# A change to a kernel

A Trainium2 kernel in raw Bass. Each change is traced through the code before it is run; then its result is given, and at the end why.

## The inputs

From the reference program:

~~~python
D_MODEL = 1024
BATCH = 1
SEQ = 256
DEPTH = 2
DEC_BATCH = 1
DEC_SEQ = 256
PAST_LEN = 128
GLA_HEADS = 4
GLA_DK = 64
GLA_DV = 128
GLA_KW = GLA_HEADS * GLA_DK
GLA_WIDTH = GLA_HEADS * GLA_DV
GLA_GATE_RANK = 16
GLA_GATE_TEMP = 16.0
GLA_CHUNK = 64
HY_WIDTH = D_MODEL - GLA_WIDTH
HY_ORDER = 2
HY_DIRS = 2
HY_SHORT = 3
HY_BANDS = 8
HY_EMB = 1 + 2 * HY_BANDS
HY_FFN = 64
HY_N_FILT = HY_ORDER * HY_DIRS * HY_WIDTH
HY_FAST_DECAY = 0.3
HY_SLOW_DECAY = 1.5
HY_DECAY_TARGET = 1e-2
D_FF = -(-8 * D_MODEL // (3 * 256)) * 256
NORM_EPS = 1e-6
IN_SIZES = (GLA_KW, GLA_KW, GLA_WIDTH, GLA_WIDTH, 2 * GLA_GATE_RANK, (HY_ORDER + 1) * HY_WIDTH)
IN_WIDTH = sum(IN_SIZES)
kernel_name = "hybrid_gla_hyena_encoder"
_drawn_inputs = setup_inputs
def setup_inputs(seed: int = 0) -> dict:
    key = jax.random.key(seed)
    keys = jax.random.split(key, 26)
    def nrm(i, shape, scale):
        return scale * jax.random.normal(keys[i], shape, jnp.float32)
    L = DEPTH
    return {
        'x_prompt': nrm(0, (BATCH, SEQ, D_MODEL), 1.0),
        'x_sample': nrm(1, (DEC_BATCH, DEC_SEQ, D_MODEL), 1.0),
        'norm_mix': 1.0 + nrm(2, (L, D_MODEL), 0.02),
        'w_in': nrm(3, (L, D_MODEL, IN_WIDTH), D_MODEL ** -0.5),
        'gla_wg_f': nrm(4, (L, GLA_GATE_RANK, GLA_KW), GLA_GATE_RANK ** -0.5),
        'gla_bg_f': nrm(5, (L, GLA_KW), 0.1),
        'gla_wg_b': nrm(6, (L, GLA_GATE_RANK, GLA_KW), GLA_GATE_RANK ** -0.5),
        'gla_bg_b': nrm(7, (L, GLA_KW), 0.1),
        'gla_norm': 1.0 + nrm(8, (L, GLA_DV), 0.02),
        'hy_conv_w': nrm(9, (L, HY_SHORT, (HY_ORDER + 1) * HY_WIDTH), 0.5),
        'hy_conv_b': nrm(10, (L, (HY_ORDER + 1) * HY_WIDTH), 0.02),
        'hy_w1': nrm(11, (L, HY_EMB, HY_FFN), HY_EMB ** -0.5),
        'hy_b1': nrm(12, (L, HY_FFN), 0.1),
        'hy_freq1': 1.0 + nrm(13, (L, HY_FFN), 0.02),
        'hy_w2': nrm(14, (L, HY_FFN, HY_FFN), HY_FFN ** -0.5),
        'hy_b2': nrm(15, (L, HY_FFN), 0.1),
        'hy_freq2': 1.0 + nrm(16, (L, HY_FFN), 0.02),
        'hy_w3': nrm(17, (L, HY_FFN, HY_N_FILT), 0.01),
        'hy_skip': nrm(18, (L, HY_ORDER, HY_WIDTH), 0.1),
        'hy_norm': 1.0 + nrm(19, (L, HY_WIDTH), 0.02),
        'w_out': nrm(20, (L, D_MODEL, D_MODEL), D_MODEL ** -0.5),
        'norm_ffn': 1.0 + nrm(21, (L, D_MODEL), 0.02),
        'w_gate': nrm(22, (L, D_MODEL, D_FF), D_MODEL ** -0.5),
        'w_up': nrm(23, (L, D_MODEL, D_FF), D_MODEL ** -0.5),
        'w_down': nrm(24, (L, D_FF, D_MODEL), D_FF ** -0.5),
        'norm_final': 1.0 + nrm(25, (D_MODEL,), 0.02),
    }
def setup_inputs(seed=0):
    import zlib
    import numpy as np
    out = dict(_drawn_inputs(seed))
    spreads = {}
    factors = {'gla_bg_f': 3.488,
     'gla_bg_b': 3.5,
     'gla_norm': 5.228,
     'hy_freq1': 3.156,
     'hy_freq2': 2.682,
     'hy_norm': 2.991,
     'norm_ffn': 2.913,
     'norm_final': 2.812}
    for name, (base, spread) in spreads.items():
        noise = np.random.default_rng([zlib.crc32(name.encode()), seed]).standard_normal(out[name].shape)
        drawn = base * np.exp(spread * noise) if base else spread * noise
        out[name] = jnp.asarray(drawn.astype(out[name].dtype))
    for name, factor in factors.items():
        out[name] = (out[name] * factor).astype(out[name].dtype)
    return out
~~~

## The kernel

This version passes the check below. Parts that the changes do not touch are left out, as marked.

~~~python
import math
from contextlib import ExitStack
import numpy as np
import concourse.bass as bass
from concourse import mybir
F32 = mybir.dt.float32
F32R = mybir.dt.float32r
U8 = mybir.dt.uint8
ALU = mybir.AluOpType
ACT = mybir.ActivationFunctionType
P = 128
D_MODEL, SEQ, NSEQ, DEPTH = 1024, 256, 2, 2
TOK = SEQ * NSEQ
HEADS, DK, DV, RANK, TEMP = 4, 64, 128, 16, 16.0
HY, ORDERS = 512, 2
EMB, FFN_HY = 17, 64
# ... lines 17 to 21 left out
TT = TOK // P
HALF = D_MODEL // 2
U_GLR = 0
U_OUT = 25
U_FFN = U_OUT + KT
U_DOWN = U_FFN + 2 * FT
UNITS = U_DOWN + FT
RING, RAW = 3, 2
KINDS = (("glr", 0), ("q", 0), ("q", 1), ("k", 0), ("k", 1), ("v", 0), ("hv", 0), ("hv", 1), ("hv", 2), ("hv", 3),
         ("v", 1), ("x1", 0), ("x1", 1), ("x1", 2), ("x1", 3), ("v", 2), ("v", 3),
         ("x2", 0), ("x2", 1), ("x2", 2), ("x2", 3), ("r", 0), ("r", 1), ("r", 2), ("r", 3))
BRANCH = {"hv": 0, "x1": CT, "x2": 2 * CT}
EVACS = [sum(k in ("v", "r") for k, _ in KINDS[:t + 1]) for t in range(U_OUT)]
CONVS = [sum(k in BRANCH for k, _ in KINDS[:t + 1]) for t in range(U_OUT)]
GROUP = 3
OUT_BANKS = ((2, 3), (4, 5), (0, 1), (6, 7))
DOWN_BANKS = ((6, 7), (0, 1), (2, 3), (4, 5))
START_BANKS = ((0, 1), (2, 3), (6, 7), (4, 5))
# ... lines 40 to 45 stand in the diff
LA, LC = 2, 4
V_AT = {(7, 0): 0, (11, 1): 1, (16, 0): 2, (17, 0): 3}
T_AT = {(10, 0): 0, (12, 0): 1, (16, 1): 2, (19, 1): 3}
D_AT = {(10, 1): 0, (11, 0): 1, (15, 0): 2, (15, 1): 3, (18, 1): 4, (19, 0): 5, (21, 0): 6, (21, 1): 7}
B_AT = {(13, 0): 0, (14, 1): 1, (17, 1): 2, (18, 0): 3, (20, 0): 4, (20, 1): 5, (22, 1): 6, (23, 0): 7}
W3_AT = {(5, 0): (0, 0), (5, 1): (0, 1), (7, 1): (1, 0), (8, 0): (1, 1)}
S_AT = ({(6, 0): (0, 2), (6, 1): (2, 4), (8, 1): (4, 6), (9, 0): (6, 8)},
        {(0, 1): (0, 2), (1, 1): (2, 4), (2, 1): (4, 6), (3, 1): (6, 8)})
C_CW = 0
C_CB = C_CW + 3 * 12
C_GN = C_CB + 12
C_BG = C_GN + 1
C_HN = C_BG + HEADS
C_B1 = C_HN + CT
C_F1 = C_B1 + 1
C_B2 = C_F1 + 1
C_F2 = C_B2 + 1
C_Z = C_F2 + 1
C_MISC = C_Z + HEADS * P
# ... lines 65 to 71 left out
K_DFT = K_FEAT + SEQ
K_INV = K_DFT + 4 * 2 * P
K_WIN = K_INV + 4 * SEQ
# ... lines 75 to 83 left out
PLACE = {g: i for i, g in enumerate(RINGED)}
class Signal:
    def __init__(self, sem, per_layer):
        self.sem, self.per_layer = sem, per_layer
    def at(self, L, n):
        return L * self.per_layer + n
class Steps:
    def __init__(self, sem):
        self.sem, self.n = sem, 0
# ... lines 93 to 95 left out
def build(nc, x_d, units_d, par_d, cst_d, mask_d, gain_d, y_d):
    with ExitStack() as ctx:
        base = (nc.sbuf_base + 63) // 64 * 64
        place = [base]
        def sb(name, cols, dt=F32, at=None):
            size = cols * (1 if dt == U8 else 4)
            off = at
            if at is None:
                off = place[0]
                place[0] += (size + 31) // 32 * 32
            return nc.alloc_sbuf_tensor_at(name, [P, cols], dt, offset=off)
        def sem(name):
            return ctx.enter_context(nc.semaphore(name))
        x = sb("x", TT * D_MODEL)[:, :].rearrange("p (t d) -> p t d", t=TT)
        h_hi = sb("h_hi", KT * TOK, F32R)[:, :].rearrange("p (k t) -> p k t", k=KT)
        h_lo = sb("h_lo", KT * TOK, F32R)[:, :].rearrange("p (k t) -> p k t", k=KT)
        w_raw = sb("w_raw", RAW * 1024)[:, :].rearrange("p (r c) -> p r c", r=RAW)
# ... lines 113 to 119 stand in the diff
        gain_at = place[0]
        gain = sb("gain", D_MODEL)
        ss = sb("ss", 2 * TT)
        rs = sb("rs", 2 * TT)
        ones = sb("ones", P)
        oss = sb("oss", HEADS * TT)
        u_tok = sb("u_tok", 2 * HY, at=xs_at)[:, :].rearrange("p (t c) -> p t c", t=2)
        prod = sb("prod", 2 * HY, at=xs_at + 8 * HY)[:, :].rearrange("p (r c) -> p r c", r=2)
        sq = sb("sq", 2 * D_MODEL, at=xs_at)[:, :].rearrange("p (s c t) -> p s c t", s=NSEQ, c=CT)
        sg = sb("sg", 2 * TOK, at=xs_at)[:, :].rearrange("p (r t) -> p r t", r=2)
        hid = sb("hid", 2 * TOK, at=xs_at + 8 * TOK)[:, :].rearrange("p (r t) -> p r t", r=2)
        mix = place[0]
        g12 = sb("g12", 2 * HEADS * TOK)
        g1 = g12[:, 0:HEADS * TOK].rearrange("p (h t) -> p h t", h=HEADS)
        g2 = g12[:, HEADS * TOK:2 * HEADS * TOK].rearrange("p (h t) -> p h t", h=HEADS)
        w_aside = sb("w_aside", 4 * 1024, F32R, at=mix)[:, :].rearrange("p (r v c) -> p r v c", r=2, v=2)
        cum_at = place[0]
        cum = sb("cum", HEADS * TOK)[:, :].rearrange("p (h t) -> p h t", h=HEADS)
# ... lines 138 to 144 stand in the diff
        kf = sb("kf", ORDERS * COMPS * HY)[:, :].rearrange("p (o f c) -> p o f c", o=ORDERS, f=COMPS)
        u_at = place[0]
        u = sb("u", 12 * TOK)[:, :].rearrange("p (c t) -> p c t", c=12)
        spec_at = place[0]
        spec = sb("spec", COMPS * HY)[:, :].rearrange("p (f c) -> p f c", f=COMPS)
        assert place[0] <= nc.sbuf_usable_end, (place[0], nc.sbuf_usable_end)
        hid_hi = sb("hid_hi", FT * TOK, F32R, at=mix)[:, :].rearrange("p (f t) -> p f t", f=FT)
        hid_lo = sb("hid_lo", FT * TOK, F32R, at=mix + 4 * FT * TOK)[:, :].rearrange("p (f t) -> p f t", f=FT)
        net_at = u_at + 8 * 4 * TOK
        assert mix + 8 * FT * TOK <= net_at
        ab = [t.rearrange("p (t k) c -> p t k c", t=2) for t in (spec, u[:, 8:12])]
        arg = sb("arg", SEQ, at=net_at)
        turn = sb("turn", SEQ, at=net_at + 4 * SEQ)
        hid1 = sb("hid1", SEQ, at=net_at + 8 * SEQ)
        hid_a = sb("hid_a", SEQ, at=gain_at)
        hid_b = sb("hid_b", SEQ, at=gain_at + 4 * SEQ)
        glr_t = sb("glr_t", TOK, at=ring_at + 16 * TOK)
        zlog = u[:, 0:HEADS]
        zneg = v_tok.rearrange("p h t c -> p h (t c)")
        silu_r = kf[:, 0]
        rstd = kf[:, 1, 0]
        mg_hi = sb("mg_hi", HEADS * TOK, F32R, at=cum_at)[:, :].rearrange("p (k t) -> p k t", k=HEADS)
        mg_lo = sb("mg_lo", HEADS * TOK, F32R, at=cum_at + 4 * HEADS * TOK)[:, :].rearrange("p (k t) -> p k t", k=HEADS)
# ... lines 168 to 174 stand in the diff
        feat = cst[0:EMB, K_FEAT:K_FEAT + SEQ]
        skip_sel = cst[:, K_ID + SKIP_ROW:K_ID + SKIP_ROW + P]
        dft = cst[:, K_DFT:K_INV].rearrange("p (f k c) -> p f k c", f=COMPS, k=2)
        inv = cst[:, K_INV:K_WIN].rearrange("p (f t) -> p f t", f=4)
        win = cst[:, K_WIN:N_CST].rearrange("p (t c) -> p t c", t=2)
        ps = ctx.enter_context(nc.psum_tensor("ps", [P, 8, TOK], F32))
        def w_tile(g, part):
            r = aside(g)
            return (w_hi, w_lo)[part][:, PLACE[g] % RING] if r is None else w_aside[:, r, part]
        def net_bank(L, n):
            return 6 + n if L == 0 else n
        def w3_bank(L, n):
            return 6 + n % 2 if L == 0 else FREE_BANKS[n]
        def norm_banks(b):
            return START_BANKS if b == 0 else OUT_BANKS if b % 2 else DOWN_BANKS
        s_x = [sem(f"s_x{tt}") for tt in range(TT)]
# ... lines 191 to 227 left out
        kfc = Signal(sem("s_kfc"), 8)
        zp = Signal(sem("s_zp"), 4)
        zabs = Signal(sem("s_zabs"), 4)
        zln = Signal(sem("s_zln"), 4)
        zmin = Signal(sem("s_zmin"), 4)
        scan = Signal(sem("s_scan"), 4)
        btd = Signal(sem("s_btd"), 4)
        qk = Signal(sem("s_qk"), 4)
        evac = Signal(sem("s_evac"), 8)
        mid = Signal(sem("s_mid"), 12)
        conv = Signal(sem("s_conv"), 12)
        expo = Signal(sem("s_expo"), 32)
        fact = Signal(sem("s_fact"), 32)
        xld = Signal(sem("s_xld"), 32)
        pair = Signal(sem("s_pair"), 16)
        cross = Signal(sem("s_cross"), 4)
        big = Signal(sem("s_big"), 4)
        put = Signal(sem("s_put"), 40)
        vtp = Signal(sem("s_vtp"), 4)
        vtc = Signal(sem("s_vtc"), 4)
        op_ = Signal(sem("s_op"), 4)
        oc = Signal(sem("s_oc"), 4)
        utp = Signal(sem("s_utp"), 8)
        utc = Signal(sem("s_utc"), 8)
        ufp = Signal(sem("s_ufp"), 8)
        prd = Signal(sem("s_prd"), 8)
        yfd = Signal(sem("s_yfd"), 8)
        invp = Signal(sem("s_invp"), 8)
        gated = Signal(sem("s_gated"), 8)
        gate = Signal(sem("s_gate"), FT)
        hidn = Signal(sem("s_hidn"), FT)
        hhi = Signal(sem("s_hhi"), FT)
        hlo = Signal(sem("s_hlo"), FT)
        dve = Steps(sem("s_dve"))
# ... lines 262 to 267 stand in the diff
            return t.rearrange("p (n e s) -> p n e s", e=2, s=s)
        def half(n):
            return slice(HALF * n, HALF * n + HALF)
        def tok(tt):
            return slice(P * tt, P * tt + P)
        block = ctx.enter_context(nc.Block())
        @block.sync
        def _(sp):
            def load_unit(g):
                if g >= RAW:
                    sp.wait_ge(s_lo, g - RAW + 1)
                sp.dma_start(w_raw[:, g % RAW], units_d[g]).then_inc(s_raw[g % RAW], 16)
            for tt in range(TT):
                sp.dma_start(x[:, tt], x_d[tt]).then_inc(s_x[tt], 16)
                if tt == 0:
                    sp.dma_start(cst[:, 0:K_DFT], cst_d[:, 0:K_DFT]).then_inc(s_id, 16)
                    sp.dma_start(gain[:, :], gain_d[0]).then_inc(s_gain, 16)
            for L in range(DEPTH):
                for n in range(UNITS):
# ... lines 287 to 289 left out
                    if L == 0 and n == 1:
                        sp.dma_start(mask_f, mask_d).then_inc(s_mask, 16)
# ... lines 292 to 309 left out
        def _(act):
            def hi_unit(g):
# ... lines 312 to 321 left out
                nc.scalar.activation(w_tile(g, 0), w_raw[:, g % RAW], ACT.Copy).then_inc(s_hi, 1)
# ... lines 323 to 337 left out
            def x_round(b, tt):
                for n in range(2):
                    act.wait_ge(xt.sem, xt.at(b, 2 * tt + n + 1))
                    nc.scalar.activation(h_hi[:, 4 * n:4 * n + 4, tok(tt)],
                                         ps[:, norm_banks(b)[tt][n], :].rearrange("p (k t) -> p k t", k=4),
                                         ACT.Copy).then_inc(xhi.sem, 1)
# ... lines 344 to 364 left out
            def round_tile(L, n):
                act.wait_ge(normed.sem, normed.at(L, n + 1))
                dst, src = (mg_hi[:, n], silu_r[:, n]) if n < HEADS else (mh_hi[:, n - HEADS], u[:, 8 + n - HEADS])
                nc.scalar.activation(dst, src, ACT.Copy).then_inc(ahi.sem, 1)
            def sine_of(L, n, dst, rows):
                act.wait_ge(turned.sem, turned.at(L, n + 1))
                nc.scalar.activation(dst[0:rows, :], arg[0:rows, :], ACT.Sin).then_inc(sine.sem, 1)
            def filter_copy(L, a, b):
                for n in range(a, b):
                    act.wait_ge(kfp.sem, kfp.at(L, n + 1))
                    nc.scalar.activation(kf[:, n // COMPS, n % COMPS], ps[:, 6 + n % 2, :], ACT.Copy)\
                        .then_inc(kfc.sem, 1)
            def gate_logs(L):
                for h in range(HEADS):
# ... lines 379 to 381 left out
                for h in range(HEADS):
                    act.wait_ge(zabs.sem, zabs.at(L, h + 1))
                    a = acs.next()
                    nc.scalar.activation(zlog[:, h], zlog[:, h], ACT.Exp, scale=-1.0).then_inc(acs.sem, 1)
                for h in range(HEADS):
                    act.wait_ge(acs.sem, a - (HEADS - 1 - h))
                    nc.scalar.activation(zlog[:, h], zlog[:, h], ACT.Ln, bias=1.0).then_inc(zln.sem, 1)
            def shift_sums(L, h):
                act.wait_ge(scan.sem, scan.at(L, h + 1))
                b, c = (t[:, h].rearrange("p (s t) -> p s t", s=NSEQ) for t in (bt, cum))
                nc.scalar.activation(b[0:DK], c[0:DK], ACT.Copy)
                nc.scalar.activation(b[DK:P, :, 1:SEQ], c[DK:P, :, 0:SEQ - 1], ACT.Copy).then_inc(btd.sem, 1)
            def evacuate(L, t):
# ... lines 395 to 399 left out
                if kind == "glr":
                    nc.scalar.activation(glr_t[:, :], b, ACT.Copy).then_inc(glrt.sem, 1)
                elif kind == "v":
                    nc.scalar.activation(u[:, 8 + i], b, ACT.Copy).then_inc(evac.sem, 1)
# ... lines 404 to 407 left out
                else:
                    c = BRANCH[kind] + i
                    if kind == "hv":
                        act.wait_ge(scan.sem, scan.at(L, HEADS))
                    if kind == "x2":
                        act.wait_ge(vtp.sem, vtp.at(L, HEADS))
                    nc.scalar.activation(u[:, c], b, ACT.Identity, bias=par[:, C_CB + c:C_CB + c + 1],
                                         scale=par[:, C_CW + 12 + c:C_CW + 13 + c]).then_inc(mid.sem, 1)
            def factors(L, slot):
                hp = step_at(slot - 4)
                if hp:
                    for l in STEPS[hp[1]]:
                        n = lvl(hp[0], l)
                        act.wait_ge(expo.sem, expo.at(L, n + 1))
                        nc.scalar.activation(ring[:, n % FACT], ring[:, n % FACT], ACT.Exp,
                                             scale=1.0 / TEMP).then_inc(fact.sem, 1)
            def cross_level(L, h):
# ... lines 425 to 443 stand in the diff
                if h == 0:
                    act.wait_ge(scan.sem, scan.at(L, HEADS))
                nc.scalar.activation(v_tok[:, h].rearrange("p t c -> p (t c)"), ps[:, 6 + h % 2, :],
                                     ACT.Copy).then_inc(vtc.sem, 1)
            def o_copy(L, h):
                act.wait_ge(op_.sem, op_.at(L, h + 1))
                nc.scalar.activation(v_tok[:, h].rearrange("p t c -> p (t c)"), ps[:, LA, :], ACT.Copy)\
                    .then_inc(oc.sem, 1)
                nc.scalar.activation(ps[:, LA, :], ps[:, LA, :], ACT.Square).then_inc(osq.sem, 1)
            def turn_copy(L, i):
                for t in range(2):
                    act.wait_ge(utp.sem, utp.at(L, 2 * i + t + 1))
                    nc.scalar.activation(u_tok[:, t], ps[:, 6 + t, :], ACT.Copy).then_inc(utc.sem, 1)
            def hyena_square(L, s):
                if s == 0:
                    act.wait_ge(gated.sem, gated.at(L, 6))
# ... lines 460 to 463 left out
                nc.scalar.activation(sq[:, s], u[:, 8:12, SEQ * s:SEQ * s + SEQ], ACT.Square).then_inc(sqd.sem, 1)
            norm(0, 0)
            for L in range(DEPTH):
                for slot in range(U_OUT):
# ... lines 468 to 477 left out
                    for h in range(HEADS):
# ... lines 479 to 489 left out
                    if slot == 24:
                        hyena_square(L, 1)
                        round_tile(L, 0)
                        round_tile(L, 1)
                    if (slot, 0) in V_AT:
                        v_copy(L, V_AT[slot, 0])
                    if (slot, 0) in T_AT:
                        turn_copy(L, T_AT[slot, 0])
                    if slot == 1:
                        gate_logs(L)
                    if slot in (2, 3):
                        shift_sums(L, slot - 2)
                    if L == 0 and slot == 3:
                        sine_of(L, 1, hid_a, P)
                    if slot in (6, 7):
                        shift_sums(L, slot - 4)
                    if L == 0 and (slot, 0) in S_AT[L]:
                        filter_copy(L, *S_AT[L][slot, 0])
                    evacuate(L, slot)
                    if L and (slot, 1) in S_AT[L]:
                        filter_copy(L, *S_AT[L][slot, 1])
                round_tile(L, 2)
                round_tile(L, 3)
                hi_unit(L * UNITS + U_OUT + 2)
                hi_unit(L * UNITS + U_OUT + 3)
                act.wait_ge(hy_inv.sem, hy_inv.at(L, 1))
                nc.scalar.activation(rstd, rstd, ACT.Sqrt).then_inc(hy_rms.sem, 1)
                round_tile(L, 4)
                round_tile(L, 5)
                hi_unit(L * UNITS + U_OUT + 4)
                round_tile(L, 6)
                round_tile(L, 7)
                for k in range(5, KT):
                    hi_unit(L * UNITS + U_OUT + k)
                b, nxt = 2 * L + 1, L * UNITS + U_FFN
                norm(b, nxt)
                for f in range(FT):
# ... lines 527 to 534 left out
                    nc.scalar.activation(hid_hi[:, f], hid[:, f % 2], ACT.Copy).then_inc(hhi.sem, 1)
# ... lines 536 to 550 left out
        def _(pool):
# ... lines 552 to 557 left out
            def rest_tile(L, n):
                pool.wait_ge(ahi.sem, ahi.at(L, n + 1))
                if n < HEADS:
                    lo, src, hi = mg_lo[:, n], silu_r[:, n], mg_hi[:, n]
                else:
                    lo, src, hi = mh_lo[:, n - HEADS], u[:, 8 + n - HEADS], mh_hi[:, n - HEADS]
                nc.gpsimd.tensor_tensor(lo, src, hi.bitcast(F32), ALU.subtract).then_inc(alo.sem, 1)
            def exponents(L, slot):
# ... lines 566 to 571 left out
                for l in STEPS[p]:
                    s, n = LEVELS[l], lvl(h, l)
                    if n >= FACT:
                        old_h, old_l = divmod(n - FACT, len(LEVELS))
                        pool.wait_ge(pair.sem, pair.at(L, 4 * old_h + STEP_OF[old_l] + 1))
                    elif l == 4:
                        pool.wait_ge(zp.sem, zp.at(L, HEADS))
                    d, b = split(ring[:, n % FACT], s), split(bt[:, h], s)
                    m = cum[:, h, s - 1:TOK:2 * s].unsqueeze(2).to_broadcast([P, TOK // (2 * s), s])
# ... lines 581 to 591 left out
            for L in range(DEPTH):
# ... lines 593 to 599 left out
                for h in range(HEADS):
# ... lines 601 to 620 left out
        def _(v):
# ... lines 622 to 660 left out
            def x_rest(b, tt, n):
                v.wait_ge(xhi.sem, xhi.at(b, 2 * tt + n + 1))
                nc.vector.tensor_tensor(h_lo[:, 4 * n:4 * n + 4, tok(tt)],
                                        ps[:, norm_banks(b)[tt][n], :].rearrange("p (k t) -> p k t", k=4),
                                        h_hi[:, 4 * n:4 * n + 4, tok(tt)].bitcast(F32),
# ... lines 666 to 688 left out
            def reduce_turn(L, n, rows, bank, b, f):
                t = arg[0:rows, :]
                k = turn[0:rows, :]
# ... lines 692 to 695 left out
                nc.vector.tensor_scalar(t, ps[0:rows, bank, 0:SEQ], par[0:rows, b:b + 1], par[0:rows, f:f + 1],
# ... lines 697 to 725 left out
            def gate_parts(L):
                for h in range(HEADS):
# ... lines 728 to 730 left out
                nc.vector.memset(bt.rearrange("p h (s t) -> p (h s) t", s=NSEQ)[DK:P, :, 0:1], 0.0)
            def evacuate(L, t):
# ... lines 733 to 735 left out
                scale, fwd, bwd = (DK ** -0.5, g2, g1) if kind == "q" else (1.0, g1, g2)
                for n in range(2):
                    h = 2 * i + n
                    rows = slice(DK * n, DK * n + DK)
                    nc.vector.tensor_scalar(fwd[0:DK, h], b[rows], scale, None, ALU.mult)
                    last = nc.vector.tensor_scalar(bwd[DK:P, h], b[rows], scale, None, ALU.mult)
                last.then_inc(qk.sem, 1)
            def gate_sums(L, h):
                v.wait_ge(zln.sem, zln.at(L, h + 1))
                v.wait_ge(zmin.sem, zmin.at(L, h + 1))
                for s in range(NSEQ):
                    cols = slice(SEQ * s, SEQ * s + SEQ)
                    last = nc.vector.tensor_tensor_scan(cum[:, h, cols], zneg[:, h, cols], zlog[:, h, cols],
                                                        0.0, ALU.add, ALU.subtract)
                last.then_inc(scan.sem, 1)
            def scaled(L, slot):
# ... lines 752 to 755 left out
                if p == 0:
                    v.wait_ge(qk.sem, qk.at(L, 3 + h // 2))
                for l in STEPS[p]:
                    s, n = LEVELS[l], lvl(h, l)
                    v.wait_ge(fact.sem, fact.at(L, n + 1))
                    f = split(ring[:, n % FACT], s)
                    nc.vector.tensor_tensor(f[:, :, 0], split(g1[:, h], s)[:, :, 0], f[:, :, 0], ALU.mult)
                    nc.vector.tensor_tensor(f[:, :, 1], split(g2[:, h], s)[:, :, 1], f[:, :, 1], ALU.mult)\
                        .then_inc(xld.sem, 1)
            def put_levels(L, slot):
                hp = step_at(slot - 5)
                if not hp or hp[1] == 0:
                    return
                h, p = hp
                v.wait_ge(pair.sem, pair.at(L, 4 * h + p + 1))
# ... lines 771 to 784 stand in the diff
                kind, i = KINDS[t]
                if kind not in BRANCH:
                    return
                c = BRANCH[kind] + i
                b = ps[:, t % 2, :].rearrange("p (s t) -> p s t", s=NSEQ)
                v.wait_ge(mid.sem, mid.at(L, CONVS[t]))
                a = dve.next()
                nc.vector.scalar_tensor_tensor(out=u_seq[:, c, :, 1:SEQ], in0=b[:, :, 0:SEQ - 1],
                                               scalar=par[:, C_CW + c:C_CW + c + 1], in1=u_seq[:, c, :, 1:SEQ],
                                               op0=ALU.mult, op1=ALU.add).then_inc(dve.sem, 1)
                v.wait_ge(dve.sem, a)
                nc.vector.scalar_tensor_tensor(out=u_seq[:, c, :, 0:SEQ - 1], in0=b[:, :, 1:SEQ],
                                               scalar=par[:, C_CW + 24 + c:C_CW + 25 + c],
                                               in1=u_seq[:, c, :, 0:SEQ - 1],
                                               op0=ALU.mult, op1=ALU.add).then_inc(conv.sem, 1)
# ... lines 800 to 810 left out
            def gating(L, n):
# ... lines 812 to 814 left out
                z = u[:, 4 * (o + 1) + 2 * b:4 * (o + 1) + 2 * b + 2, SEQ * s:SEQ * s + SEQ]
                nc.vector.tensor_tensor(z, ps[:, 6 + b, :].rearrange("p (c t) -> p c t", c=2), z, ALU.mult)\
                    .then_inc(gated.sem, 1)
            def o_sum(L, h):
                v.wait_ge(osq.sem, osq.at(L, h + 1))
                nc.vector.tensor_reduce(oss[:, TT * h:TT * h + TT], ps[:, LA, :].rearrange("p (t c) -> p t c", t=TT),
                                        mybir.AxisListType.X, ALU.add).then_inc(osum.sem, 1)
            def o_gate(L, h):
                v.wait_ge(otp.sem, otp.at(L, h + 1))
                v.wait_ge(evac.sem, evac.at(L, EVACS[U_OUT - HEADS + h]))
# ... lines 825 to 828 left out
            nc.vector.tensor_copy(mask.rearrange("p l d c -> p (l d c)"), mask_f).then_inc(s_pre0, 1)
            v.wait_ge(s_pre0, 1)
            v.wait_ge(s_par, 16)
            for L in range(DEPTH):
                for slot in range(U_OUT):
# ... lines 834 to 861 left out
                    for h in range(HEADS):
                        if slot == 4 * h + 9:
                            o_sum(L, h)
                    if slot == 21:
                        v.wait_ge(osum.sem, osum.at(L, HEADS))
                        nc.vector.tensor_scalar(oss[:, :], oss[:, :], 1.0 / DV, EPS, ALU.mult, ALU.add)\
                            .then_inc(o_ms.sem, 1)
                    if slot == 22:
# ... lines 870 to 873 left out
                        for h in range(HEADS):
                            nc.vector.tensor_tensor(
                                v_tok[:, h], v_tok[:, h],
                                oss[:, TT * h:TT * h + TT].unsqueeze(2).to_broadcast([P, TT, DV]),
# ... lines 878 to 923 left out
        def _(pe):
# ... lines 925 to 929 left out
            def rows(banks, g, act_hi, act_lo, start, stop):
# ... lines 931 to 937 left out
            def first_unit(b, g, bank, n):
                pe.wait_ge(s_lo, g + 1)
                cols = slice(SEQ * n, SEQ * n + SEQ)
                for k in range(KT):
# ... lines 942 to 944 left out
                    last = passes(ps[:, bank, cols], g, k, h_hi[:, k, cols], h_lo[:, k, cols], k == 0, k == KT - 1)
# ... lines 946 to 957 left out
            def net_one(L):
                pe.wait_ge(s_par, 16 * (L + 1))
                nc.tensor.matmul(ps[0:FFN_HY, net_bank(L, 0), 0:SEQ], par[0:EMB, C_W1:C_W1 + FFN_HY], feat, start=True,
                                 stop=True).then_inc(net.sem, 1)
            def net_two(L):
                pe.wait_ge(sine.sem, sine.at(L, 1))
                nc.tensor.matmul(ps[:, net_bank(L, 1), 0:SEQ], par[0:FFN_HY, C_W2:C_W2 + P], hid1[0:FFN_HY, :],
# ... lines 965 to 989 left out
                        pe.wait_ge(kfc.sem, kfc.at(L, n - 1))
                    for t in range(2):
                        last = nc.tensor.matmul(ps[:, 6 + n % 2, :], dft[:, n % COMPS, t], ab[n // COMPS][:, t, n % 2],
                                                start=t == 0, stop=t == 1)
                    last.then_inc(kfp.sem, 1)
            def low_rank_gates(L):
                for h in range(HEADS):
                    if h == 0:
                        pe.wait_ge(glrt.sem, glrt.at(L, 1))
                    nc.tensor.matmul(ps[:, 2 + h, :], par[:, C_Z + P * h:C_Z + P * h + P], glr_t[:, :],
                                     start=True, stop=True).then_inc(zp.sem, 1)
            def level_step(L, h, p):
                pe.wait_ge(xld.sem, xld.at(L, lvl(h, STEPS[p][-1]) + 1))
                ways = [slice(DK * way, DK * way + DK) for way in range(2)]
                if p == 0:
# ... lines 1005 to 1011 stand in the diff
                        for way, rows in enumerate(ways):
                            j, i = (low, up) if way == 0 else (up, low)
                            last = nc.tensor.matmul(ps[:, LC + way, P * q:P * q + P], xl[rows, j], xl[rows, i],
                                                    start=True, stop=True)
                    last.then_inc(pair.sem, 1)
                    return
                if p == 1:
# ... lines 1019 to 1047 stand in the diff
                pe.wait_ge(evac.sem, evac.at(L, EVACS[t]))
                if h == 0:
                    pe.wait_ge(kfc.sem, kfc.at(L, 8 if L else 4))
                if h in (1, 2):
                    pe.wait_ge(prd.sem, prd.at(L, 2 * h))
                if h == 3:
                    pe.wait_ge(utc.sem, utc.at(L, 6))
                for n in range(TT):
                    last = nc.tensor.transpose(ps[:, 6 + h % 2, P * n:P * n + P], u[:, 8 + h, tok(n)], ident)
                last.then_inc(vtp.sem, 1)
            def attend(L, h):
# ... lines 1059 to 1070 stand in the diff
                for n in range(TT):
                    last = nc.tensor.transpose(ps[:, 2 + h, P * n:P * n + P], v_tok[:, h, n], ident)
                last.then_inc(otp.sem, 1)
            def turn_tokens(L, i):
                o, s = divmod(i, 2)
                if i < 2:
                    pe.wait_ge(conv.sem, conv.at(L, CT))
                    pe.wait_ge(vtc.sem, vtc.at(L, i + 1))
                    pe.wait_ge(kfc.sem, kfc.at(L, 8))
                else:
                    pe.wait_ge(gated.sem, gated.at(L, 2 * s + 2))
                    pe.wait_ge(vtc.sem, vtc.at(L, HEADS if s else 3))
                if i:
                    pe.wait_ge(prd.sem, prd.at(L, 2 * i))
                for t in range(2):
                    for c in range(CT):
                        last = nc.tensor.transpose(ps[:, 6 + t, P * c:P * c + P],
                                                   u[:, 4 * o + c, SEQ * s + P * t:SEQ * s + P * t + P], ident)
# ... lines 1089 to 1102 left out
            def back(L, n):
# ... lines 1104 to 1107 left out
                if i == 1:
                    pe.wait_ge(vtc.sem, vtc.at(L, HEADS))
                for c in range(2):
                    for f in range(COMPS):
                        last = nc.tensor.matmul(ps[:, 6 + b, SEQ * c:SEQ * c + SEQ],
# ... lines 1113 to 1115 left out
            def sum_square(L, s):
                pe.wait_ge(sqd.sem, sqd.at(L, s + 1))
                pe.wait_ge(gated.sem, gated.at(L, 7))
                for c in range(CT):
                    last = nc.tensor.matmul(ps[:, 6, SEQ * s:SEQ * s + SEQ], ones[:, :], sq[:, s, c],
                                            start=c == 0, stop=c == CT - 1)
                last.then_inc(stat.sem, 1)
            def side(L, slot, at):
                if at == 1:
# ... lines 1125 to 1127 left out
                    for h in range(HEADS):
# ... lines 1129 to 1160 left out
            for L in range(DEPTH):
# ... lines 1162 to 1191 left out
                for k in range(KT - GROUP):
# ... lines 1193 to 1195 left out
                    for tt in range(TT):
# ... lines 1197 to 1202 left out
                        a_hi, a_lo = (mg_hi[:, k], mg_lo[:, k]) if k < HEADS else (mh_hi[:, k - HEADS], mh_lo[:, k - HEADS])
                        last = rows(OUT_BANKS[tt], g, a_hi[:, tok(tt)], a_lo[:, tok(tt)], k == 0, False)
                    last.then_inc(s_unit, 1)
                for tt in range(TT):
                    for k in range(KT - GROUP, KT):
# ... lines 1208 to 1211 left out
                        last = rows(OUT_BANKS[tt], g, mh_hi[:, k - HEADS, tok(tt)], mh_lo[:, k - HEADS, tok(tt)], False,
# ... lines 1213 to 1249 left out
                for f in range(FT - GROUP):
# ... lines 1251 to 1253 left out
                    for tt in range(TT):
# ... lines 1255 to 1258 left out
                        last = rows(DOWN_BANKS[tt], g, hid_hi[:, f, tok(tt)], hid_lo[:, f, tok(tt)], f == 0, False)
                    last.then_inc(s_unit, 1)
                for tt in range(TT):
                    for f in range(FT - GROUP, FT):
# ... lines 1263 to 1266 left out
                        last = rows(DOWN_BANKS[tt], g, hid_hi[:, f, tok(tt)], hid_lo[:, f, tok(tt)], False,
# ... lines 1268 to 1278 left out
def constants():
    t = np.arange(SEQ)
    n = 2 * SEQ
    def angle(f):
        return np.pi * ((t[:, None] * (2 * f[None, :] + 1)) % (2 * n)) / n
    f = np.arange(P)
    dft = np.stack([np.cos(angle(f)), -np.sin(angle(f)), np.cos(angle(f + P)), -np.sin(angle(f + P))])
    back = dft.transpose(0, 2, 1) * 2.0 / n
    dft = dft.reshape(COMPS, 2, P, P).transpose(2, 0, 1, 3).reshape(P, -1)
    back = back.transpose(1, 0, 2).reshape(P, -1)
    pos = np.linspace(0.0, 1.0, SEQ, dtype=np.float32)
    w = (np.float32(2.0 * math.pi / SEQ) * np.arange(SEQ, dtype=np.float32))[:, None]
    bands = np.linspace(1e-4, 7.0, 8, dtype=np.float32)
    feats = np.concatenate([pos[:, None], np.cos(bands * w), -np.sin(bands * w)], axis=-1)
    slow, fast = math.log(1e-2) / 1.5, math.log(1e-2) / 0.3
    deltas = np.abs(np.linspace(slow, fast, HY, dtype=np.float32))
    win = np.exp(-pos[:, None] * deltas).reshape(2, P, HY).transpose(1, 0, 2).reshape(P, -1)
# ... lines 1296 to 1303 stand in the diff
        masks[:, l, 1] = same & (j // s % 2 == 1) & (i // s % 2 == 0)
    return cst, masks.reshape(P, -1)
def columns(v):
    return v.reshape(-1, P).T
def pack_units(a, L):
    def tiles(w):
        return w.reshape(KT, P, -1, P).transpose(2, 1, 0, 3).reshape(-1, P, KT * P)
    w_in = a["w_in"][L]
    first = {"q": 0, "k": 256, "v": 512, "r": 1024, "hv": 1568, "x1": 2080, "x2": 2592}
    cols = [np.tile(w_in[:, 1536:1568], (1, 4)) if kind == "glr" else w_in[:, first[kind] + P * i:first[kind] + P * i + P]
            for kind, i in KINDS]
    gate, up = tiles(a["w_gate"][L]), tiles(a["w_up"][L])
    return np.concatenate([
        tiles(np.concatenate(cols, axis=1)), a["w_out"][L].reshape(KT, P, D_MODEL),
        np.stack([gate, up], axis=1).reshape(-1, P, KT * P), a["w_down"][L].reshape(FT, P, D_MODEL),
    ])
def pack_par(a, L):
    par = np.zeros((P, N_PAR), np.float32)
# ... lines 1322 to 1325 left out
    for h in range(HEADS):
        k = slice(DK * h, DK * h + DK)
# ... lines 1328 to 1334 left out
    for d in range(2):
        rows = slice(FFN_HY * d, FFN_HY * (d + 1))
        par[rows, C_B2] = a["hy_b2"][L]
        par[rows, C_F2] = a["hy_freq2"][L]
        par[0:FFN_HY, C_W2 + FFN_HY * d:C_W2 + FFN_HY * (d + 1)] = a["hy_w2"][L]
        par[rows, C_W3:N_PAR] = a["hy_w3"][L].reshape(FFN_HY, ORDERS, 2, HY)[:, :, d].reshape(FFN_HY, -1)
# ... lines 1341 to 1343 left out
def kernel(**inputs):
    import concourse.bacc as bacc
    from concourse.bass_utils import run_bass_kernel_spmd
    a = {k: np.asarray(v) for k, v in inputs.items()}
    xs = np.concatenate([a["x_prompt"].reshape(SEQ, D_MODEL), a["x_sample"].reshape(SEQ, D_MODEL)])
    cst, masks = constants()
    gains = np.stack([a[k][L] for L in range(DEPTH) for k in ("norm_mix", "norm_ffn")] + [a["norm_final"]])
    arrays = {
        "in_x": np.ascontiguousarray(xs.reshape(TT, P, D_MODEL)),
        "in_units": np.ascontiguousarray(np.concatenate([pack_units(a, L) for L in range(DEPTH)])),
        "in_par": np.stack([pack_par(a, L) for L in range(DEPTH)]),
        "in_cst": cst,
        "in_mask": masks,
        "in_gain": np.ascontiguousarray(np.broadcast_to(gains[:, None], (2 * DEPTH + 1, P, D_MODEL))),
# ... lines 1358 to 1364 left out
    y = r.results[0]["out_y"].reshape(NSEQ, 1, SEQ, D_MODEL)
    return np.ascontiguousarray(y[0]), np.ascontiguousarray(y[1])
~~~

## The check

Each version is built for the chip and then run in the instruction-level simulator with its race detector on. The run must end, and the outputs must be finite and agree with the reference within bounds. A version can fail by a data race, a semaphore race, a deadlock, NaN or inf, wrong values, a read of memory that it has not written, or a refusal by the build. The simulator fills memory that was never written with NaN and refuses most reads of bytes that still belong to an earlier tile.

## Change 1, to the kernel above

~~~diff
--- before.py
+++ after.py
@@ -40,6 +40,7 @@
 FREE_BANKS = (0, 1, 6, 7)
 LEVELS = (128, 64, 32, 16, 8, 4, 2, 1)
 MASKED = (16, 8, 4, 2, 1)
+BLOCK = 64
 STEPS = ((0,), (1, 2, 3), (4, 5), (6, 7))
 STEP_OF = (0, 1, 1, 1, 2, 2, 3, 3)
 FACT = 6
@@ -113,7 +114,7 @@
         w_hi = sb("w_hi", RING * 1024, F32R)[:, :].rearrange("p (r c) -> p r c", r=RING)
         w_lo = sb("w_lo", RING * 1024, F32R)[:, :].rearrange("p (r c) -> p r c", r=RING)
         cst = sb("cst", N_CST)
-        mask = sb("mask", 2 * len(MASKED) * P, U8)[:, :].rearrange("p (l d c) -> p l d c", l=len(MASKED), d=2)
+        mask = sb("mask", 2 * len(MASKED) * BLOCK, U8)[:, :].rearrange("p (l d c) -> p l d c", l=len(MASKED), d=2)
         par = sb("par", N_PAR)
         xs_at = place[0]
         xs = sb("xs", 2 * D_MODEL)[:, :].rearrange("p (r d) -> p r d", r=2)
@@ -138,7 +139,8 @@
         bt = sb("bt", HEADS * TOK)[:, :].rearrange("p (h t) -> p h t", h=HEADS)
         ring_at = place[0]
         ring = sb("ring", FACT * TOK)[:, :].rearrange("p (r t) -> p r t", r=FACT)
-        amat = sb("amat", 4 * SEQ)[:, :].rearrange("p (k s j i) -> p k s j i", k=2, s=NSEQ, j=2)
+        near = sb("near", TT * 3 * BLOCK)[:, :].rearrange("p (n c) -> p n c", n=TT)
+        far = sb("far", 2 * SEQ)[:, :].rearrange("p (s j i) -> p s j i", s=NSEQ, j=2)
         vt_at = place[0]
         v_tok = sb("v_tok", HEADS * TOK)[:, :].rearrange("p (h t c) -> p h t c", h=HEADS, t=TT)
         kf_at = place[0]
@@ -168,7 +170,7 @@
         mh_hi = sb("mh_hi", CT * TOK, F32R, at=ring_at)[:, :].rearrange("p (k t) -> p k t", k=CT)
         mh_lo = sb("mh_lo", CT * TOK, F32R, at=ring_at + 4 * CT * TOK)[:, :].rearrange("p (k t) -> p k t", k=CT)
         assert ring_at + 8 * CT * TOK <= vt_at
-        mask_f = sb("mask_f", 2 * len(MASKED) * P, at=vt_at)[:, :]
+        mask_f = sb("mask_f", 2 * len(MASKED) * BLOCK, at=vt_at)[:, :]
         diag = sb("diag", 2 * P, at=vt_at + 12 * TOK)[:, :].rearrange("p (r t) -> p r t", r=2)
         u_seq = u.rearrange("p c (s t) -> p c s t", s=NSEQ)
         ident = cst[:, K_ID:K_ID + P]
@@ -262,6 +264,11 @@
         acs = Steps(sem("s_acs"))
         def lvl(h, l):
             return h * len(LEVELS) + l
+        def level_bank(l):
+            return LA if l in STEPS[2] else LC
+        def level_cols(l):
+            n = int(l == STEPS[STEP_OF[l]][-1] and l > 3)
+            return slice(SEQ * n, SEQ * n + SEQ)
         def step_at(n):
             return divmod(n, len(STEPS)) if 0 <= n < HEADS * len(STEPS) else None
         def split(t, s):
@@ -425,19 +432,20 @@
                 act.wait_ge(pair.sem, pair.at(L, 4 * h + 1))
                 if h:
                     act.wait_ge(op_.sem, op_.at(L, h))
-                nc.scalar.activation(amat[:, 1, :, 0], ps[:, LC, 0:SEQ].rearrange("p (s i) -> p s i", s=NSEQ), ACT.Copy)
-                nc.scalar.activation(amat[:, 1, :, 1], ps[:, LC + 1, 0:SEQ].rearrange("p (s i) -> p s i", s=NSEQ),
+                nc.scalar.activation(far[:, :, 0], ps[:, LC, 0:SEQ].rearrange("p (s i) -> p s i", s=NSEQ), ACT.Copy)
+                nc.scalar.activation(far[:, :, 1], ps[:, LC + 1, 0:SEQ].rearrange("p (s i) -> p s i", s=NSEQ),
                                      ACT.Copy).then_inc(cross.sem, 1)
             def big_levels(L, h):
                 act.wait_ge(pair.sem, pair.at(L, 4 * h + 2))
                 a = acs.next()
-                nc.scalar.activation(amat[:, 0].rearrange("p s j i -> p (s j i)"), ps[:, LA, :], ACT.Copy)\
-                    .then_inc(acs.sem, 1)
+                diagonal, forward, backward = near[:, :, BLOCK:2 * BLOCK], ps[:, LA, :], ps[:, LA + 1, :]
+                forward, backward = (t.rearrange("p (l n c) -> p l n c", l=2, n=TT) for t in (forward, backward))
+                nc.scalar.activation(diagonal, forward[:, 0], ACT.Copy).then_inc(acs.sem, 1)
+                nc.scalar.activation(near[0:64, :, 2 * BLOCK:3 * BLOCK], forward[0:64, 1], ACT.Copy)
+                nc.scalar.activation(near[64:P, :, 0:BLOCK], backward[64:P, 1], ACT.Copy)
                 act.wait_ge(acs.sem, a)
-                bw = ps[:, LA + 1, :].rearrange("p (s j i) -> p s j i", s=NSEQ, j=2)
-                for rows, cols in ((slice(64, P), slice(0, 64)), (slice(32, 64), slice(0, 32)),
-                                   (slice(96, P), slice(64, 96))):
-                    last = nc.scalar.activation(amat[rows, 0, :, :, cols], bw[rows, :, :, cols], ACT.Copy)
+                for rows in (slice(32, 64), slice(96, P)):
+                    last = nc.scalar.activation(diagonal[rows, :, 0:32], backward[rows, 0, :, 0:32], ACT.Copy)
                 last.then_inc(big.sem, 1)
             def v_copy(L, h):
                 act.wait_ge(vtp.sem, vtp.at(L, h + 1))
@@ -771,14 +779,13 @@
                 if p == 1:
                     v.wait_ge(big.sem, big.at(L, h + 1))
                 done = 10 * h + (0, 0, 2, 6)[p]
-                for l in ((3,), (4, 5), (7, 6))[p - 1]:
+                for l in (3,) if p == 1 else STEPS[p]:
                     for way in range(2):
                         if done:
                             v.wait_ge(put.sem, put.at(L, done))
                         nc.vector.copy_predicated(
-                            amat[:, 0].rearrange("p s j i -> p (s j) i"),
-                            mask[:, l - 3, way].unsqueeze(1).to_broadcast([P, 4, P]),
-                            ps[:, (LC if l % 2 else LA) + way, :].rearrange("p (n c) -> p n c", n=4))\
+                            near[:, :, BLOCK:2 * BLOCK], mask[:, l - 3, way].unsqueeze(1).to_broadcast([P, TT, BLOCK]),
+                            ps[:, level_bank(l) + way, level_cols(l)].rearrange("p (n c) -> p n c", n=TT))\
                             .then_inc(put.sem, 1)
                         done += 1
             def short_conv(L, t):
@@ -1005,7 +1012,7 @@
                     if h == 0:
                         pe.wait_ge(zmin.sem, zmin.at(L, HEADS))
                     else:
-                        pe.wait_ge(put.sem, put.at(L, 10 * h - 2))
+                        pe.wait_ge(put.sem, put.at(L, 10 * h))
                     xl = ring[:, lvl(h, 0) % FACT]
                     for q in range(NSEQ):
                         low, up = slice(SEQ * q, SEQ * q + P), slice(SEQ * q + P, SEQ * q + SEQ)
@@ -1019,29 +1026,36 @@
                     if h:
                         pe.wait_ge(osum.sem, osum.at(L, h))
                     for n in range(TT):
-                        nc.tensor.matmul(ps[:, LA, P * n:P * n + P], g1[:, h, tok(n)], g2[:, h, tok(n)],
-                                         start=True, stop=True)
+                        for e in range(2):
+                            cols = slice(P * n + BLOCK * e, P * n + BLOCK * e + BLOCK)
+                            nc.tensor.matmul(ps[BLOCK * e:BLOCK * e + BLOCK, LA, BLOCK * n:BLOCK * n + BLOCK],
+                                             g1[:, h, cols], g2[:, h, cols], start=True, stop=True)
                     for l in (1, 2):
                         s, xl = LEVELS[l], ring[:, lvl(h, l) % FACT]
-                        for q in range(NSEQ):
-                            for n in range(SEQ // (2 * s)):
-                                low, up = 2 * s * n, 2 * s * n + s
+                        for n in range(TT):
+                            for m in range(P // (2 * s)):
+                                low, up = P * n + 2 * s * m, P * n + 2 * s * m + s
                                 for way, rows in enumerate(ways):
                                     j, i = (low, up) if way == 0 else (up, low)
-                                    col = SEQ * q + P * (j // P) + i % P
-                                    nc.tensor.matmul(ps[j % P:j % P + s, LA + way, col:col + s],
-                                                     xl[rows, SEQ * q + j:SEQ * q + j + s],
-                                                     xl[rows, SEQ * q + i:SEQ * q + i + s], start=True, stop=True)
+                                    col = BLOCK * n + (SEQ if l == 1 else i % BLOCK)
+                                    nc.tensor.matmul(ps[j % P:j % P + s, LA + way, col:col + s], xl[rows, j:j + s],
+                                                     xl[rows, i:i + s], start=True, stop=True)
                     pe.wait_ge(cross.sem, cross.at(L, h + 1))
                 else:
-                    pe.wait_ge(put.sem, put.at(L, 10 * h + (0, 0, 2, 6)[p]))
-                    pe.wait_ge(big.sem, big.at(L, h + 1))
+                    if p == 2:
+                        pe.wait_ge(big.sem, big.at(L, h + 1))
+                    else:
+                        pe.wait_ge(put.sem, put.at(L, 10 * h + 2))
                 for l in (3,) if p == 1 else STEPS[p]:
                     xl = ring[:, lvl(h, l) % FACT]
                     for n in range(TT):
-                        for way, rows in enumerate(ways):
-                            last = nc.tensor.matmul(ps[:, (LC if l % 2 else LA) + way, P * n:P * n + P],
-                                                    xl[rows, tok(n)], xl[rows, tok(n)], start=True, stop=True)
+                        for e in range(2):
+                            cols = slice(P * n + BLOCK * e, P * n + BLOCK * e + BLOCK)
+                            at = level_cols(l).start + BLOCK * n
+                            for way, rows in enumerate(ways):
+                                last = nc.tensor.matmul(
+                                    ps[BLOCK * e:BLOCK * e + BLOCK, level_bank(l) + way, at:at + BLOCK],
+                                    xl[rows, cols], xl[rows, cols], start=True, stop=True)
                 last.then_inc(pair.sem, 1)
             def turn_v(L, h):
                 t = KINDS.index(("v", h))
@@ -1059,12 +1073,15 @@
                 pe.wait_ge(put.sem, put.at(L, 10 * h + 10))
                 pe.wait_ge(cross.sem, cross.at(L, h + 1))
                 pe.wait_ge(vtc.sem, vtc.at(L, h + 1))
-                for s in range(NSEQ):
-                    for i in range(2):
-                        for j in range(2):
-                            last = nc.tensor.matmul(ps[:, LA, P * (2 * s + i):P * (2 * s + i) + P],
-                                                    amat[:, int(i != j), s, j], v_tok[:, h, 2 * s + j],
-                                                    start=j == 0, stop=j == 1)
+                lower, upper = (slice(0, 64), slice(BLOCK, 3 * BLOCK)), (slice(64, P), slice(0, 2 * BLOCK))
+                for n in range(TT):
+                    s, j = n // 2, 1 - n % 2
+                    first, second = (upper, lower) if n % 2 else (lower, upper)
+                    o = ps[:, LA, P * n:P * n + P]
+                    nc.tensor.matmul(o, near[first[0], n, first[1]], v_tok[first[0], h, n], start=True, stop=False)
+                    nc.tensor.matmul(o, far[:, s, j], v_tok[:, h, 2 * s + j], start=False, stop=False)
+                    last = nc.tensor.matmul(o, near[second[0], n, second[1]], v_tok[second[0], h, n],
+                                            start=False, stop=True)
                 last.then_inc(op_.sem, 1)
             def turn_o(L, h):
                 pe.wait_ge(osc.sem, osc.at(L, h + 1))
@@ -1296,8 +1313,8 @@
     mid = np.zeros((P, SEQ))
     mid[:EMB] = feats.T
     cst = np.concatenate([np.eye(P, P + P // 2), mid, dft, back, win], axis=1).astype(np.float32)
-    masks = np.zeros((P, len(MASKED), 2, P), np.float32)
-    j, i = np.meshgrid(np.arange(P), np.arange(P), indexing="ij")
+    masks = np.zeros((P, len(MASKED), 2, BLOCK), np.float32)
+    j, i = np.meshgrid(np.arange(P) % BLOCK, np.arange(BLOCK), indexing="ij")
     for l, s in enumerate(MASKED):
         same = j // (2 * s) == i // (2 * s)
         masks[:, l, 0] = same & (j // s % 2 == 0) & (i // s % 2 == 1)
~~~

### Trace

1. Hunks in diff order.
- `BLOCK = 64` is new. `mask` and `mask_f` shrink from 1280 to 640 columns.
- `amat` (1024 columns) becomes `near` (4 x 192) and `far` (512).
- `level_bank` and `level_cols` are new.
- `cross_level` writes `far`, and `big_levels` writes `near` from banks LA=2 and LA+1=3.
- `put_levels` takes levels in `STEPS` order, from half banks.
- `level_step` changes its waits, with outputs 64 partitions high.
- `attend` uses three matmuls per token tile.
- `constants` builds masks 64 wide.

2. Space and aliases. `near` takes 3072 bytes and `far` 2048, against 4096 for `amat`: +1024. `mask` gives back 640, for a net +384.
Alias asserts: ring 12288 + 5120 = 17408 >= 8*4*512 = 16384.
From `mix` to `u_at`: 16384+8192+8192+12288+5120+8192+16384 = 74752. Adding 16384 gives 91136, against 8*22*512 = 90112. Both asserts hold, and `hid_lo` now ends 1024 bytes below `net_at`.
Total, with `N_PAR` 2621 (part of it is left out): 120064 before `mix`, +74752, +24576 for `u`, +8192 for `spec`, about 227584 plus the base. The former total was about 227200. It already exceeds 208 KiB, so this build's `sbuf_usable_end` must lie higher. Against 224 KiB = 229376 about 1792 bytes remain before the base. The exact end is not printed, so a small doubt stays.

3. Level placement. `STEPS` is (0),(1,2,3),(4,5),(6,7).
- Level 3: bank 4, columns 0:256.
- Level 4: bank 2, 0:256. Level 5: bank 2, 256:512.
- Level 6: bank 4, 0:256. Level 7: bank 4, 256:512.
- Way 1 takes bank +1.

The DVE's `level_cols(l)` with `n=TT` gives [128,4,64], matching `near[:, :, 64:128]` and the mask broadcast. The PE writes `level_cols(l).start + 64*n` at partitions 64e for e=0,1, so all 128 partitions of each 64-column slot are filled.

4. Step p=1. `g1` against `g2`, n=0, e=1: tokens 64:128, output partitions 64:128, columns 0:64 of bank 2. n=3, e=1: tokens 448:512, columns 192:256.
Level 1, s=64, m=0 only, n=2: low=256, up=320. Way 0 goes to `ps[0:64, 2, 384:448]`, way 1 to `ps[64:128, 3, 384:448]`.
Level 2, s=32, n=0, m=1: low=64, up=96. Way 0: partitions 64:96, bank 2, columns 32:64, overwriting the diagonal product with start=True. Way 1: partitions 96:128, bank 3, columns 0:32.
Does `big_levels` read anything unwritten? `forward[:, 0]` is bank 2, 0:256, fully written. `forward[0:64, 1]` and `backward[64:P, 1]` are exactly level 1. `backward[rows, 0, :, 0:32]` with rows 32:64 and 96:128 is exactly level 2 way 1. Nothing outside is read.

5. Columns of `near`. Lower partitions hold keys 0..63: queries 0..63 at 64:128 and 64..127 at 128:192. Upper partitions: queries 0..63 at 0:64, and 64..127 at 64:128. `attend` reads `near[0:64, n, 64:192]` and `near[64:P, n, 0:128]`, both 128 queries in natural order. The unwritten corners (lower 0:64, upper 128:192) are never touched.

6. Same-engine overlap on ACT. The diagonal copy increments `acs`, and the wait `act.wait_ge(acs.sem, a)` stands before the two 32-row overwrites. The two side copies touch other columns. `big` rides on the last of this strict FIFO queue.

7. Bank 4/5 reuse. Head h's p=0 writes banks 4 and 5, last read by the puts of levels 6 and 7 of head h-1. The wait is now `put.at(L, 10 * h)`. Counts: p=1 does 2 puts, p=2 four, p=3 four, ending at 10(h-1)+10 = 10h. This covers every read.
Can the higher value deadlock? The old value 10h-2 fell inside the same `put_levels` call of step 4h-1, and the two remaining puts wait only on earlier puts. No new cycle arises.
Level 3 at p=1 writes bank 4 after `cross.at(L, h + 1)`, so ACT's reads of both banks are finished. p=3 writes 4 and 5 after `put.at(L, 10 * h + 2)`, which is both ways of level 3. The DVE may then be reading levels 4 and 5 in banks 2 and 3: different banks.

8. Bank 2/3 reuse. p=2 waits `big.at(L, h + 1)`. The only readers of banks 2/3 since p=1 are those ACT copies; the level 3 puts read 4/5. `attend` waits put 10h+10, so levels 4 and 5 have been read. p=1 of the next head waits `osum.at(L, h)`, and bank 3's last puts are behind the p=0 wait of step 7.

9. Overwriting `near` and `far` while the previous `attend` reads. `cross_level` waits `op_.at(L, h)`. `big_levels` waits `pair` 4h+2, and that PE step waits `osum.at(L, h)`, which follows `op_`. Ordered by either path. The puts of p=1 wait `big`; later puts chain on `put`.

10. Row tiles in `attend`. The Trainium skill's PSUM page warns that two TensorE writes from different row tiles into one bank and quadrant can collide. Bank 2 order: n=0 is rows 0:64, full, rows 64:128; n=1 is rows 64:128, full, rows 0:64; n=2 starts with rows 0:64. Different half-height tiles never adjoin; a full-height matmul, sharing rows with both, stands between them. Before n=0 the way 0 levels used rows 0:64 for bank 2; after n=3 the next writer, `g1`/`g2`, is full height. In the level steps way 0 always goes to the even bank and way 1 to the odd one. The two e tiles write different quadrants, which that page allows.

11. Accumulation. The first matmul of each n has start=True over all 128 partitions; the next two add. The start of n+1 clears bits across the bank, but group n is already complete. Only bits are cleared, so its data stays.

12. Values. n=1: s=0, j=0, so `far[:, 0, 0]` with `v_tok[:, h, 0]`. Way 0 of level 0 has keys in tile 0 and queries in tile 1: correct. n=2: s=1, j=1, `far[:, 1, 1]` with tile 3: correct.
Masks use j%64 and i<64 with s up to 16; blocks of 2s=32 divide 64, so the pattern repeats properly. Levels 32, 16, 8, 4, 2 and 1 cover every off-diagonal entry of the 64 block.

13. Operand legality and mask load. Partition starts are 0, 32, 64, 96, and lhsT and rhs share them. Copies keep source and destination starts equal. The host array is (128, 640), matching `mask_f`. The DRAM declaration sits in omitted lines and cannot be confirmed.

14. Weighing. No fault is found. The riskiest new access is PE step p=3 writing banks 4/5, closed by `put.at(L, 10 * h + 2)`, together with the row-tile order in `attend`, closed by `first, second = (upper, lower) if n % 2 else (lower, upper)`. Remaining doubts are the SBUF end and omitted lines. The forecast is that the version will pass.

Verdict before the run: it passes the check (chance of passing: 86 in 100).

### Result

The version failed with a data race.

~~~text
PsumBankConflict: PSUM bank conflict (core 0): PE WRITE(ps) and the earlier PE WRITE(ps) both use PSUM bank 2, partitions 0-31, and nothing orders them: the earlier instruction is PE instruction #421 and engine PE is only synchronized with PE instructions through #390. PSUM collision: two Tensor Engine matmuls from different row tiles (stationary operands at SBUF partitions 0 and 64, tiling mode 64x128) write the same PSUM bank quadrant (partitions 0-127 and 0-127) without ordering. The PE array runs different row tiles of one tiling mode concurrently; on trn2 this is NRT error 1004 (PSUM_COLLISION) at 4 or more fp32 columns per matmul and silently wrong sums at 1-2 columns.
Prior Instruction I-4723 :  PE Matmult wait:S[s_vtc]>=1 out=[dt.float32@ps_set+1024:[[4096, 128], [1, 128]]] in=[dt.float32@v_tok_76_set:[[2048, 64], [1, 128]], dt.float32@near_74_set+64:[[768, 64], [1, 128]]] start_tensor_calc=True stop_tensor_calc=False tile_size=(64, 128) tile_position=(0, 0) 
Current Instruction I-4725 :  PE Matmult out=[dt.float32@ps_set+1024:[[4096, 128], [1, 128]]] in=[dt.float32@v_tok_76_set+131072:[[2048, 64], [1, 128]], dt.float32@near_74_set+49152:[[768, 64], [1, 128]]] start_tensor_calc=False stop_tensor_calc=True tile_size=(64, 128) tile_position=(64, 0) 
~~~

## Trying a fix

The conflict is in bank 2, on `ps` partitions 0-127. The prior instruction I-4723 is the opening matmul of `attend` for n=0, with operands at partition 0 and `tile_position=(0, 0)`. The current one, I-4725, is the closing matmul, with operands at partition 64 and `tile_position=(64, 0)`. PE is synchronized only through #390, before #421. Step 10 trusted the full-height `far` matmul between them, but it carries no wait. The change's split into `near[first[0], n, first[1]]` and `near[second[0], n, second[1]]` brought this in. All four n have the same slip. A repair must make each closing half wait for the completion of the opening half. Waiting inside each n keeps every accumulation group whole, whereas regrouping halves across n would interleave groups in one bank. In `level_step`, opposite halves use different banks.

~~~diff
--- before.py
+++ after.py
@@ -262,4 +262,5 @@
         hlo = Signal(sem("s_hlo"), FT)
         dve = Steps(sem("s_dve"))
+        halves = Steps(sem("s_halves"))
         acs = Steps(sem("s_acs"))
         def lvl(h, l):
@@ -1079,6 +1080,9 @@
                     first, second = (upper, lower) if n % 2 else (lower, upper)
                     o = ps[:, LA, P * n:P * n + P]
-                    nc.tensor.matmul(o, near[first[0], n, first[1]], v_tok[first[0], h, n], start=True, stop=False)
+                    a = halves.next()
+                    nc.tensor.matmul(o, near[first[0], n, first[1]], v_tok[first[0], h, n], start=True,
+                                     stop=False).then_inc(halves.sem, 1)
                     nc.tensor.matmul(o, far[:, s, j], v_tok[:, h, 2 * s + j], start=False, stop=False)
+                    pe.wait_ge(halves.sem, a)
                     last = nc.tensor.matmul(o, near[second[0], n, second[1]], v_tok[second[0], h, n],
                                             start=False, stop=True)
~~~

Each closing half now waits for its opening half. The next tile opens with the same rows as the previous close, so its own increment also covers that close by PE completion order. Each awaited increment precedes its wait, and the next increment follows it, so neither deadlock nor a semaphore race arises. One semaphore is added, with 32 increments. The remaining risks are the semaphore total and faults the early stop hid; both look small. Chance of passing: 88 in 100.

The patched version passed the check.

The pass confirms that a completion wait between the opposite halves satisfies the race detector; the patched version was not run on a chip. The patch cures the fault and keeps the 64-wide blocks and the half-height matmuls. The "must" above is too strict: a completion wait is one repair, and writing the two halves to separate banks would avoid this collision too, at the cost of adding the two results afterwards. The body of `halves.next()` stands in left-out lines; the printed use of `acs.next()` and `dve.next()` shows that it returns the count to wait for. No other printed place shows the pair.

## Why change 1 failed

The Trainium skill's PSUM page states the deciding rule: different row tiles may not access one PSUM bank at the same time, and software has to synchronize them. Before the change, `attend` contracted `amat[:, int(i != j), s, j]` over all 128 partitions, so bank 2 received no writes from opposite half-height row tiles. Whether a full-height matmul in between would prevent the overlap on a chip was not run.

The trace in hindsight. Step 10 found the right place, cited the right warning and listed the order "n=0 is rows 0:64, full, rows 64:128". It then closed the suspicion because "a full-height matmul, sharing rows with both, stands between them". That such a matmul orders the two tiles was assumed, while the cited page asks software for synchronization.

The three `wait_ge` calls of the failing `attend` all stand before its loop, so two unsynchronized writes from partitions 0 and 64 into bank 2 were readable before the run. Program order of matmuls did not close the matter, since the same page reports collisions between row tiles. The patched version puts a wait on `halves` exactly there and passes.

Step 14 repeats the error by naming the alternation of `upper` and `lower` as the closing line. That alternation only keeps different row tiles from being adjacent. The `put` counts of steps 7 and 8 hold.

To carry over. When a change lets matmuls from different row tiles of one tiling mode write the same quadrant of one PSUM bank, whether or not they accumulate, check that something makes the later one wait for the earlier one's completion; a full-height matmul between them does not satisfy the checker. Writes to different banks need no such wait.
